# A change to a kernel

A Trainium2 kernel in raw Bass. Each change is traced through the code before it is run; then its result is given, and at the end why.

## The inputs

From the reference program:

~~~python
D_MODEL = 2048
BATCH = 1
SEQ = 1024
DEPTH = 1
CHUNK = 64
HEAD_DIM = 64
N_HEADS = 16
N_KV_HEADS = 2
GROUP = N_HEADS // N_KV_HEADS
ATTN_WIDTH = N_HEADS * HEAD_DIM
KV_WIDTH = N_KV_HEADS * HEAD_DIM
WINDOW = 128
WINDOW_CHUNKS = WINDOW // CHUNK
BAND = WINDOW_CHUNKS * CHUNK
N_BUCKETS = 32
MAX_DISTANCE = 128
CONV_WIDTH = D_MODEL // 2
CONV_K = 3
D_MIX = ATTN_WIDTH + CONV_WIDTH
SPLIT_SIZES = (ATTN_WIDTH, KV_WIDTH, KV_WIDTH, ATTN_WIDTH,
               CONV_WIDTH, CONV_WIDTH, CONV_WIDTH, CONV_WIDTH)
SPLIT_POINTS = tuple(int(s) for s in np.cumsum(SPLIT_SIZES)[:-1])
IN_COLS = int(sum(SPLIT_SIZES))
EPS = 1e-6
NEG = -1e30
kernel_name = "hymba_swa_sink_shortconv_t5bias"
_drawn_inputs = setup_inputs
def setup_inputs(seed: int = 0) -> dict:
    key = jax.random.key(seed)
    ks = jax.random.split(key, 9)
    f32 = jnp.float32
    x = jax.random.normal(ks[0], (BATCH, SEQ, D_MODEL), f32)
    norm_w = 1.0 + 0.02 * jax.random.normal(ks[1], (DEPTH, D_MODEL), f32)
    w_in = jax.random.normal(ks[2], (DEPTH, D_MODEL, IN_COLS), f32) * D_MODEL ** -0.5
    sinks = jax.random.normal(ks[3], (DEPTH, N_HEADS), f32)
    conv_w = jax.random.normal(ks[4], (DEPTH, CONV_K, CONV_WIDTH), f32) * CONV_K ** -0.5
    conv_b = 0.01 * jax.random.normal(ks[5], (DEPTH, CONV_WIDTH), f32)
    w_out = jax.random.normal(ks[6], (DEPTH, D_MIX, D_MODEL), f32) * D_MIX ** -0.5
    rel_bias = 0.5 * jax.random.normal(ks[7], (N_BUCKETS, N_HEADS), f32)
    final_norm_w = 1.0 + 0.02 * jax.random.normal(ks[8], (D_MODEL,), f32)
    return {"x": x, "norm_w": norm_w, "w_in": w_in, "sinks": sinks,
            "conv_w": conv_w, "conv_b": conv_b, "w_out": w_out,
            "rel_bias": rel_bias, "final_norm_w": final_norm_w}
def setup_inputs(seed=0):
    import zlib
    import numpy as np
    out = dict(_drawn_inputs(seed))
    spreads = {}
    factors = {'norm_w': 3.449, 'sinks': 64.0, 'conv_b': 61.587, 'final_norm_w': 8.186, 'rel_bias': 5.706}
    for name, (base, spread) in spreads.items():
        noise = np.random.default_rng([zlib.crc32(name.encode()), seed]).standard_normal(out[name].shape)
        drawn = base * np.exp(spread * noise) if base else spread * noise
        out[name] = __import__('jax').numpy.asarray(drawn.astype(out[name].dtype))
    for name, factor in factors.items():
        out[name] = (out[name] * factor).astype(out[name].dtype)
    return out
~~~

## The kernel

This version passes the check below. Parts that the changes do not touch are left out, as marked.

~~~python
import math
from contextlib import ExitStack
import numpy as np
import concourse.bass as bass
from concourse import mybir
F32 = mybir.dt.float32
F32R = mybir.dt.float32r
ALU = mybir.AluOpType
ACT = mybir.ActivationFunctionType
AX_X = mybir.AxisListType.X
P = 128
D = 2048
# ... lines 13 to 29 left out
N = 512
ST = S // P
KT = D // P
HK = KT // 2
QP = HK // 2
# ... lines 35 to 41 left out
GATES, QKV, CONV0, OUT0, OUT1 = 0, 1, 2, 6, 7
BLOCKS = 8
ORDER = [(2, 1, 3, 6, 7, 5, 4)] + [(2, 1, 6, 7, 5, 3, 4)] * 5 + [(1, 2, 3, 6, 7, 5, 4), (2, 1, 6, 7, 5, 3, 4)]
AT = [{p: i for i, p in enumerate(o)} for o in ORDER]
ON_CHIP = (GATES, OUT0)
# ... lines 47 to 49 left out
LEN = 7 * QP
STEPS = BLOCKS * LEN
# ... lines 52 to 58 left out
def at(b, p, q=0):
    return b * LEN + AT[b][p] * QP + q
def place(n):
    return n // LEN, ORDER[n // LEN][n % LEN // QP], n % QP
# ... lines 63 to 66 left out
def tiles_done(b, p, t):
    return sum(7 * (w - 1) for w in WIDE[:b]) + AT[b][p] * (WIDE[b] - 1) + t + 1
BANK, BANK_BEFORE = {}, {}
def _banks():
    held, free, loose = {}, [0, 1, 2, 3, 4, 5], []
    for b in range(BLOCKS):
# ... lines 73 to 78 left out
        for p in ORDER[b]:
            if (b, p) == (GATES, 3):
# ... lines 81 to 109 left out
def _slots():
    holder, loads, stores = {}, {}, {}
    for n in range(STEPS):
# ... lines 113 to 147 left out
def build(nc, x, norm_w, w_in, sinks, conv_w, conv_b, w_out, rel_bias, final_norm_w, one_hot, out):
    ctx = ExitStack()
    with ctx:
        def sem(name):
            return ctx.enter_context(nc.semaphore(name))
        def sb(name, shape, offset, dt=F32):
            return nc.alloc_sbuf_tensor_at(name, shape, dt, offset=16512 + offset)[(slice(None),) * len(shape)]
# ... lines 155 to 161 left out
        raw = sb("raw", [P, 2, KT, N], 0)
# ... lines 163 to 183 left out
        xw = sb("xw", [P, 2, 2, HK, P], Z + 32 * KB, F32R)
# ... lines 185 to 203 left out
        y_back = [z[:, 0, 0:HK, :].rearrange("p (t a) c -> p t (a c)", t=4),
                  z[:, 0, HK:, :].rearrange("p (t a) c -> p t (a c)", t=4)]
# ... lines 206 to 236 left out
        s1_ready = sem("s1_ready")
        s2_ready = sem("s2_ready")
        s3_ready = sem("s3_ready")
        s4_ready = sem("s4_ready")
# ... lines 241 to 245 left out
        w_lo_ready = sem("w_lo_ready")
# ... lines 247 to 335 left out
        def wait_raw(engine, b, c, q):
            parts = sum(2 if CONV0 <= i < OUT0 else 1 for i in range(b + 1))
            engine.wait_ge(raw_loaded[8 * c + q], 16 * parts)
        block = ctx.enter_context(nc.Block())
        @block.sync
        def _(sp):
            def load_raw(b, c, j):
                k = slice(2 * j, 2 * j + 2)
                if b > 0:
                    p = {(0, 0): 7, (0, 1): 3, (1, 0): 5, (1, 1): 4}[c, j // QP]
                    sp.wait_ge(w_lo_ready, at(b - 1, p, j % QP) + 1)
                if b == GATES:
# ... lines 348 to 350 left out
                elif b < OUT0:
                    m = b - CONV0
                    for r in range(2):
                        op = sp.dma_start(raw[:, c, k, r * 2 * P:(r + 1) * 2 * P],
# ... lines 355 to 361 left out
                sp.dma_start(raw[:, c, k, :], src).then_inc(raw_loaded[8 * c + j], 16)
            def load_more(c, h):
                if (c, h) == (0, 0):
                    sp.wait_ge(x_lo_ready, x_index(at(GATES, 7, QP - 1), 1) + 1)
                sp.dma_start(x_raw[:, c, h * HK:(h + 1) * HK, :],
                             w_in_v[:, h * HK:(h + 1) * HK, K_ROW + c * P:K_ROW + (c + 1) * P]
                             ).then_inc(more_loaded[2 * c + h], 16)
            def load_x(n):
                b, p, q = place(n)
                made = GATES if b < OUT0 else OUT0
# ... lines 372 to 375 left out
                if x_pair(n) > 1 and n - (made + 1) * LEN < 2:
                    sp.wait_ge(x_lo_ready, x_index(at(made, 6, QP - 1), 1) + 1)
                    sp.wait_ge(t3_ready, QP * (1 if made == GATES else 2))
                    sp.wait_ge(t4_ready, QP * (1 if made == GATES else 2))
                for i in range(2):
                    k, turn = S_TURN[at(made, p, q), i]
# ... lines 382 to 384 left out
                sp.dma_start(to.rearrange("p i a c -> p (i a c)").bitcast(F32),
                             x_park[0 if made == GATES else 1, at(made, p, q) % LEN].rearrange("p i c -> p (i c)")
# ... lines 387 to 427 left out
            def load_qk(u):
# ... lines 429 to 431 left out
                for c in range(2):
                    half = slice(c * HEAD, (c + 1) * HEAD)
# ... lines 434 to 457 left out
            def load_mix(h, j):
                k = slice(2 * j, 2 * j + 2)
                sp.wait_ge(o_stored, 16 * UNITS)
                if j >= QP:
                    sp.wait_ge(conv_stored[h], 16 * (j - QP + 1))
                if (h, j // QP) == (1, 0):
                    sp.wait_ge(conv_step, conv_count(OUT0 - 1, 20))
                if (h, j // QP) == (1, 1):
# ... lines 466 to 505 left out
            for j in (4, 5, 6, 7, 0, 1):
                load_raw(GATES, 0, j)
            for n in range(-3, STEPS):
                if n + 3 < STEPS and (n + 3) // LEN not in ON_CHIP and n + 3 >= LEN:
# ... lines 510 to 519 left out
                b, p, q = place(n)
                i = AT[b][p]
                if b == GATES and n < 2:
                    load_x_tile(6 + n)
                    load_raw(GATES, 0, 2 + n)
                if b == GATES and 2 <= n < 6:
                    load_raw(GATES, 1, n - 2)
                    load_raw(GATES, 1, QP + n - 2)
                for quarter in range(4):
# ... lines 529 to 539 left out
                    if b == GATES:
# ... lines 541 to 561 left out
                    elif b < OUT0:
                        if b == CONV0 and (i, q, quarter) == (0, 1, 0):
                            store_qkv(3, 1, 0)
                            load_bias()
                            load_qk(0)
                            load_v(0)
                        if b > CONV0 and (i, q, quarter) == (0, 0, 2):
                            store_conv(b - 1, 1)
                        if b > CONV0 and (i, q, quarter) == (0, 2, 2):
                            store_conv(b - 1, 0)
                        if b == OUT0 - 1 and quarter == 2:
                            if i == 5:
                                load_mix(0, q)
                            if i == 6 and q < 3:
                                load_mix(0, QP + q)
                    elif b == OUT0:
                        if (i, q, quarter) == (0, 0, 2):
                            store_conv(b - 1, 1)
                        if (i, q, quarter) == (0, 2, 2):
                            store_conv(b - 1, 0)
                            for j in range(4, 7):
                                load_mix(1, j)
                            load_mix(0, 7)
                        if (i, q, quarter) == (0, 3, 2):
                            load_mix(1, 7)
                            for j in range(4):
                                load_mix(1, j)
                        if (i, q, quarter) == (3, 0, 0):
                            store_y(0, 0, 0)
                        if (i, q, quarter) == (6, 3, 2):
                            store_y(1, 1, 1)
                    elif b == OUT1:
                        if (i, q, quarter) == (0, 0, 3):
                            store_y(2, 0, 1)
                        if (i, q, quarter) == (0, 3, 0):
                            store_y(3, 1, 0)
                        if (i, q, quarter) == (1, 0, 0):
                            load_final_row()
                            load_back(0)
                            load_back(1)
                if n + 2 < STEPS:
                    b, p, q = place(n + 2)
                    if b + 1 < BLOCKS:
                        if p == 3:
                            load_raw(b + 1, 0, QP + q)
                        elif p == 7:
                            load_raw(b + 1, 0, q)
                        elif p == 5:
                            load_raw(b + 1, 1, q)
                        elif p == 4:
                            load_raw(b + 1, 1, QP + q)
                for l in (2 * n + 3, 2 * n + 4):
                    if 0 <= l < 2 * STEPS and l // (2 * LEN) in ON_CHIP and (l >= 3):
                        store_x(l // 2, l % 2)
            for h in (1, 0):
                for t in range(4):
                    store_out(h, t)
            sp.wait_ge(out_stored, 16 * 3 * ST)
        @block.gpsimd
        def _(pool):
            pool.memset(ident[:, :], 0.0).then_inc(ident_zero, 1)
            pool.memset(minus_half, -0.5).then_inc(minus_half_ready, 1)
            pool.wait_ge(ident_zero, 1)
            pool.affine_select(out=ident[:, :], in_=ident[:, :], compare_op=ALU.not_equal, fill=1.0, base=0,
                               pattern=[[-1, P]], channel_multiplier=1).then_inc(ident_ready, 1)
            pool.wait_ge(minus_half_ready, 1)
# ... lines 628 to 651 stand in the diff
                pool.wait_ge(more_loaded[2], 16)
                pool.wait_ge(more_loaded[3], 16)
                pool.tensor_tensor(a21, a21, a22, ALU.add).then_inc(more_s_ready, 1)
            def more_s2():
                pool.wait_ge(more_lo_ready, AT[QKV][1] + 1)
                pool.wait_ge(more_s_ready, 1)
                pool.tensor_tensor(a11, a21, a11, ALU.subtract).then_inc(more_s_ready, 1)
            def more_s4():
                pool.wait_ge(more_lo_ready, AT[QKV][2] + 1)
                pool.wait_ge(more_s_ready, 2)
                pool.tensor_tensor(a12, a12, a11, ALU.subtract).then_inc(more_s_ready, 1)
            def more_s3():
                pool.wait_ge(more_lo_ready, AT[QKV][6] + 1)
                pool.wait_ge(more_s_ready, 3)
                pool.tensor_tensor(a11, a22, a11, ALU.subtract).then_inc(more_s_ready, 1)
            def add_resid(b, i):
                c, h = ((0, 0), (1, 1), (0, 1), (1, 0))[i]
                if i == 0:
                    pool.wait_ge(sum_ready, sum_count(b, ORDER[b][1], 3))
                elif i == 3:
                    pool.wait_ge(copy_ready, copy_count(b, 7, 3))
                    pool.wait_ge(sum_ready, sum_count(b, 5, 3))
                else:
                    pool.wait_ge(sum_ready, sum_count(b, 3 if i == 2 and b == OUT1 else 5, 3))
                d0 = ((b - OUT0) * 2 + c) * N
                pool.dma_start(e[:, i, :, :], x_v[:, h * 4:h * 4 + 4, d0:d0 + N], accum_op=ALU.add
                               ).then_inc(resid_added[i], 16)
            def weight_y(t):
                pool.wait_ge(final_row_loaded, 16)
                pool.wait_ge(y_back_loaded[0], 16)
                pool.tensor_tensor(y_back[0][:, t, :], y_back[0][:, t, :], final_row[:, 0:2 * N], ALU.mult
                                   ).then_inc(y_weighted, 1)
                pool.wait_ge(y_squared, 16 + t + 1)
                pool.tensor_tensor(e[:, 0, t, :], e[:, 0, t, :], final_row[:, 2 * N:3 * N], ALU.mult
                                   ).then_inc(y_weighted, 1)
            def y_inv_std(i):
                tile = (4 + i) % 8
                pool.wait_ge(y_var_ready, i + 1)
                pool.tensor_tensor(y_rstd[:, tile:tile + 1], y_var[:, tile:tile + 1], minus_half, ALU.pow
                                   ).then_inc(y_rstd_ready, 1)
            for t in range(4):
                x_inv_std(t)
# ... lines 694 to 719 stand in the diff
                    elif (i, q) == (1, 3):
                        more_s2()
                    elif (i, q) == (2, 0):
                        more_s4()
                    elif (i, q) == (3, 1):
                        more_s3()
                if n < OUT0 * LEN:
                    continue
                b, p, q = place(n)
                i = AT[b][p]
                if (i, q) == (2, 0):
                    add_resid(b, 0)
                if b == OUT0:
                    if (i, q) == (6, 0):
                        for j in (1, 2, 3):
                            add_resid(b, j)
                else:
                    if (i, q) == (5, 0):
                        add_resid(b, 3)
                        add_resid(b, 1)
                        for t in range(4):
                            weight_y(t)
                    if (i, q) == (6, 0):
                        add_resid(b, 2)
            for i in range(ST):
                y_inv_std(i)
        @block.scalar
        def _(act):
            def w_hi(n):
                b, p, q = place(n)
                c, h = W_HOME[p]
# ... lines 751 to 763 stand in the diff
                act.activation(w_ring[:, n % NW, :, 0, :], raw[:, c, k:k + 2, :], ACT.Copy).then_inc(w_hi_ready, 1)
            def x_hi(n, i):
                b, p, q = place(n)
                h, k = X_HOME[p]
                kt16 = k * HK + 2 * q + i
                made = 0 if b == GATES else 1
                if p in (1, 2, 3):
                    if b == GATES:
                        act.wait_ge(hn_ready, PLACED_AT[4 * h + 3, kt16 // 4] + 1)
                    else:
                        act.wait_ge(mix_loaded[8 * h + kt16 // 2], 16)
                elif p == 6:
                    act.wait_ge(t2_ready, QP * made + q + 1)
                elif p == 7:
                    act.wait_ge(t3_ready, QP * made + q + 1)
                elif p == 5:
                    act.wait_ge(t1_ready, QP * made + q + 1)
                else:
                    act.wait_ge(t4_ready, QP * made + q + 1)
                for was, j in X_BEFORE[n, i]:
                    act.wait_ge(step_done, was + 1)
                    if was // LEN in ON_CHIP:
                        act.wait_ge(x_stored[S_TURN[was, j][0]], S_TURN[was, j][1])
                act.activation(x_halves(n)[i][:, 0, :], z[:, h, kt16, :], ACT.Copy).then_inc(x_hi_ready, 1)
            def square_x(t):
                act.wait_ge(x_tile_loaded[t % 4], 16 * (t // 4 + 1))
                if t >= 1:
                    act.wait_ge(x_squared, t)
                act.activation(square, x_tile[t % 4].rearrange("p (a c) -> p a c", c=P), ACT.Square,
                               accum_out=x_ssq[:, t:t + 1]).then_inc(x_squared, 1)
            def copy_out(b, p, t):
                to = (0, 2, 3)[COPIED[b].index(p)]
                if t == 0:
                    if to == 0:
                        if b == GATES:
                            act.wait_ge(x_turned, PLACED_AT[4, 1] + 1)
                        elif b == QKV:
                            act.wait_ge(gate_ready, 8)
                            act.wait_ge(gate_stored[0], 16)
                        elif b == CONV0:
                            act.wait_ge(qkv_stored, 16 * 4)
                        elif b <= OUT0:
                            act.wait_ge(conv_step, conv_count(b - 1, 17))
                        else:
                            act.wait_ge(y_stored[0], 16)
                    elif to == 2:
                        if b == GATES:
                            act.wait_ge(x_turned, PLACED_AT[6, 1] + 1)
                        elif b == QKV:
                            act.wait_ge(gate_stored[2], 16)
                        elif b == CONV0:
                            act.wait_ge(qkv_stored, 16 * 12)
                        elif b <= OUT0:
                            act.wait_ge(conv_step, conv_count(b - 1, 20))
                        else:
                            act.wait_ge(y_stored[2], 16)
                    else:
                        if b == GATES:
                            act.wait_ge(x_turned, PLACED_AT[7, 1] + 1)
                        elif b == QKV:
                            act.wait_ge(gate_stored[3], 16)
                        elif b == CONV0:
                            act.wait_ge(qkv_stored, 16 * 16)
# ... lines 827 to 832 left out
                else:
                    act.wait_ge(step_done, at(b, p, QP - 1) + 1)
                act.activation(e_tile(b, to, t), banks[:, BANK[b, p, t], :], ACT.Copy).then_inc(copy_ready, 1)
            def tanh_gate(i, half):
                to = (1, 0, 0, 0)[i]
                p = (ORDER[GATES][1], 5, 5, 4)[i]
                act.wait_ge(sum_ready, sum_count(GATES, p, 3))
# ... lines 840 to 845 left out
                pair = slice(2 * half, 2 * half + 2)
                act.activation(e[:, to, pair, :], e[:, i, pair, :], ACT.Tanh, scale=0.5).then_inc(gate_tanh, 1)
            def more_hi(p):
                i = AT[QKV][p]
# ... lines 850 to 860 left out
                if i >= 2:
                    act.wait_ge(step_done, at(QKV, ORDER[QKV][i - 2], QP - 1) + 1)
                act.activation(xw[:, i % 2, 0, :, :], x_raw[:, c, h * HK:(h + 1) * HK, :], ACT.Copy
# ... lines 864 to 890 left out
            def move_o_lo(u):
                act.wait_ge(pv_done, u + 1)
                for par in range(2):
                    rows, other = (slice(i * HEAD, (i + 1) * HEAD) for i in (par, 1 - par))
# ... lines 895 to 930 left out
            for n in range(STEPS):
                b, p, q = place(n)
                i = AT[b][p]
                for quarter in range(4):
                    if q == QP - 1 and quarter > 0 and p in COPIED[b]:
                        copy_out(b, p, quarter - 1)
                    if quarter == 0 and n > 0 and q == 0:
                        was_b, was_p, _ = place(n - 1)
# ... lines 939 to 951 left out
                    if quarter == 0:
                        l = 2 * n + 3
                        if l < 2 * STEPS and l // (2 * LEN) in ON_CHIP:
                            x_hi(l // 2, l % 2)
                        if n + 2 < STEPS:
                            w_hi(n + 2)
                        l += 1
                        if l < 2 * STEPS and l // (2 * LEN) in ON_CHIP:
# ... lines 960 to 962 left out
                    if quarter == 2 and q == QP - 2:
                        if b == QKV and i < 6:
                            more_hi(ORDER[QKV][i + 1])
                        if b == GATES and i == 6:
                            more_hi(ORDER[QKV][0])
                    if b == GATES:
# ... lines 969 to 971 left out
                            tanh_gate(1, quarter // 2)
                        if (i, q) == (6, 2) and quarter in (0, 1):
                            tanh_gate(2, quarter)
                    elif b == QKV:
                        if (i, q) == (0, 0) and quarter in (1, 3):
                            tanh_gate(3, quarter // 2)
                        if (i, q, quarter) == (2, 0, 1):
                            qkv_hi(0)
                        if (i, q, quarter) == (5, 0, 1):
                            qkv_hi(1)
                        if (i, q, quarter) == (6, 0, 1):
                            qkv_hi(2)
                    elif b <= OUT0:
                        if b == CONV0 and (i, q, quarter) == (0, 0, 1):
                            qkv_hi(3)
                        if b > CONV0 and (i, q, quarter) == (0, 0, 1):
                            tanh_conv(b - 1, 0)
                        if b < OUT0 and (i, q, quarter) == (5, 0, 2):
                            tanh_conv(b, 1)
                    if b >= OUT0:
                        if i == 2 and q == 2:
                            square_y(b, 0, quarter)
                        if b == OUT0 and i == 6 and q == 2:
                            square_y(b, 1, quarter)
                        if b == OUT1 and i == 0 and q == 0:
                            square_y(OUT0, 2, quarter)
                        if b == OUT1 and i == 0 and q == 1:
                            square_y(OUT0, 3, quarter)
                        if b == OUT1 and i == 5 and q == 2:
                            square_y(b, 1, quarter)
                        if b == OUT1 and i == 6 and q == 2:
                            square_y(b, 2, quarter)
            for t in range(4):
                square_y(OUT1, 3, t)
                scale_y(t)
        @block.vector
        def _(dve):
            def w_lo(n):
                b, p, q = place(n)
                c, h = W_HOME[p]
                k = h * HK + 2 * q
                dve.wait_ge(w_hi_ready, n + 1)
                dve.tensor_tensor(w_ring[:, n % NW, :, 1, :], raw[:, c, k:k + 2, :], w_ring[:, n % NW, :, 0, :],
                                  ALU.subtract).then_inc(w_lo_ready, 1)
            def x_lo(n, i):
                b, p, q = place(n)
                h, k = X_HOME[p]
                half = x_halves(n)[i]
                dve.wait_ge(x_hi_ready, x_index(n, i) + 1)
                dve.tensor_tensor(half[:, 1, :], z[:, h, k * HK + 2 * q + i, :], half[:, 0, :], ALU.subtract
                                  ).then_inc(x_lo_ready, 1)
            def x_variance(t):
                dve.wait_ge(x_squared, t + 1)
                dve.tensor_scalar(x_var[:, t:t + 1], x_ssq[:, t:t + 1], 1.0 / D, EPS, ALU.mult, ALU.add
                                  ).then_inc(x_var_ready, 1)
            def scale_x(t):
                dve.wait_ge(x_rstd_ready, t + 1)
                dve.tensor_scalar(x_tile[t % 4], x_tile[t % 4], x_rstd[:, t:t + 1], None, ALU.mult).then_inc(x_normed, 1)
            def place_hn(t, g):
                i = PLACED_AT[t, g]
                if (t, g) == (7, 2):
                    dve.wait_ge(x_squared, ST)
                dve.wait_ge(x_turned, i + 1)
                dve.tensor_tensor(z[:, t // 4, 4 * g:4 * g + 4, t % 4 * P:(t % 4 + 1) * P],
# ... lines 1036 to 1041 stand in the diff
                    dve.wait_ge(hn_ready, PLACED_AT[7, q // 2] + 1)
                else:
                    dve.wait_ge(mix_loaded[q], 16)
                    dve.wait_ge(mix_loaded[8 + q], 16)
                dve.tensor_tensor(z[:, 1, k, :], z[:, 1, k, :], z[:, 0, k, :], ALU.subtract).then_inc(t1_ready, 1)
            def t2(b, q):
                k, high = slice(2 * q, 2 * q + 2), slice(HK + 2 * q, HK + 2 * q + 2)
                dve.wait_ge(x_lo_ready, x_index(at(b, 3, q), 1) + 1)
                dve.wait_ge(t1_ready, (QP if b == OUT0 else 0) + q + 1)
                dve.tensor_tensor(z[:, 1, high, :], z[:, 1, high, :], z[:, 1, k, :], ALU.subtract).then_inc(t2_ready, 1)
            def t3(b, q):
                k, high = slice(2 * q, 2 * q + 2), slice(HK + 2 * q, HK + 2 * q + 2)
                dve.wait_ge(x_lo_ready, x_index(at(b, 1, q), 1) + 1)
                dve.wait_ge(t2_ready, (QP if b == OUT0 else 0) + q + 1)
                dve.tensor_tensor(z[:, 0, k, :], z[:, 1, high, :], z[:, 0, k, :], ALU.subtract).then_inc(t3_ready, 1)
            def t4(b, q):
                high = slice(HK + 2 * q, HK + 2 * q + 2)
                dve.wait_ge(x_lo_ready, x_index(at(b, 2, q), 1) + 1)
                dve.wait_ge(t2_ready, (QP if b == OUT0 else 0) + q + 1)
                dve.tensor_tensor(z[:, 0, high, :], z[:, 1, high, :], z[:, 0, high, :], ALU.subtract).then_inc(t4_ready, 1)
            def sums(b, p, t):
                if t == 0 and p == 5:
                    if b == QKV:
                        dve.wait_ge(gate_stored[1], 16)
                    elif b == CONV0:
                        dve.wait_ge(qkv_stored, 16 * 8)
                    elif CONV0 < b <= OUT0:
                        dve.wait_ge(conv_stored[1], 16 * (b - CONV0))
                    elif b == OUT1:
                        dve.wait_ge(y_stored[1], 16)
                if b == OUT1 and p == 4 and t == 3:
                    dve.wait_ge(step_done, STEPS - TAIL + 1)
                elif t < WIDE[b] - 1:
                    dve.wait_ge(tile_done, tiles_done(b, p, t))
                else:
                    dve.wait_ge(step_done, at(b, p, QP - 1) + 1)
                ps = banks[:, BANK[b, p, t], :]
                e0, e1, e2, e3 = (e_tile(b, i, t) for i in range(4))
                if p in (1, 2):
                    dve.wait_ge(copy_ready, copy_count(b, ORDER[b][0], t))
                    dve.tensor_tensor(e0, e0, ps, ALU.add).then_inc(sum_ready, 1)
                elif p == 6:
                    dve.wait_ge(copy_ready, copy_count(b, 3, t))
                    dve.tensor_tensor(e2, e2, ps, ALU.add).then_inc(sum_ready, 1)
                elif p == 5 and b in ON_CHIP:
                    dve.wait_ge(copy_ready, copy_count(b, 7, t))
                    dve.tensor_tensor(e1, e3, ps, ALU.add)
                    dve.wait_ge(sum_ready, sum_count(b, 6, t))
                    dve.tensor_tensor(e2, e2, ps, ALU.add).then_inc(sum_ready, 1)
                elif p == 5:
                    dve.wait_ge(copy_ready, copy_count(b, 7, t))
                    dve.tensor_tensor(e1, e3, ps, ALU.add).then_inc(sum_ready, 1)
                elif p == 3:
                    dve.wait_ge(copy_ready, copy_count(b, 6, t))
                    dve.tensor_tensor(e2, e2, ps, ALU.add).then_inc(sum_ready, 1)
                else:
                    dve.wait_ge(sum_ready, sum_count(b, 5, t))
                    if b >= OUT0:
                        dve.wait_ge(resid_added[3], 16 * (b - OUT0 + 1))
                    dve.tensor_tensor(e3, e3, ps, ALU.subtract).then_inc(sum_ready, 1)
            def silu_gate(i, half):
                at_tanh = (1, 0, 0, 0)[i]
                pair = slice(2 * half, 2 * half + 2)
                dve.wait_ge(gate_tanh, 2 * i + half + 1)
                dve.scalar_tensor_tensor(out=e[:, i, pair, :], in0=e[:, at_tanh, pair, :], scalar=1.0,
                                         in1=e[:, i, pair, :], op0=ALU.add, op1=ALU.mult).then_inc(gate_ready, 1)
            def more_lo(p):
                i = AT[QKV][p]
                c, h = W_HOME[p]
                dve.wait_ge(more_hi_ready, i + 1)
                dve.tensor_tensor(xw[:, i % 2, 1, :, :], x_raw[:, c, h * HK:(h + 1) * HK, :], xw[:, i % 2, 0, :, :],
                                  ALU.subtract).then_inc(more_lo_ready, 1)
            def qkv_lo(i):
                dve.wait_ge(qkv_hi_ready, 2 * i + 2)
                dve.tensor_tensor(e[:, i, :, :].bitcast(F32R), e[:, i, :, :], stage[:, :, :], ALU.subtract
                                  ).then_inc(qkv_lo_ready, 1)
                dve.tensor_tensor(e_more[:, i, :].bitcast(F32R), e_more[:, i, :], stage_more[:, :], ALU.subtract
# ... lines 1119 to 1125 left out
            def attention_setup():
# ... lines 1127 to 1131 left out
                for kv in range(KVH):
                    for par in range(2):
                        rows = slice(par * CHUNK, (par + 1) * CHUNK)
# ... lines 1135 to 1137 left out
            def shift_logits(u):
# ... lines 1139 to 1145 left out
                dve.scalar_tensor_tensor(out=logits[kv][:, :, lo:BAND], in0=logit_ps[:, :, 1, lo:],
                                         scalar=-SCALE, in1=bias[:, kv * PAIRS:(kv + 1) * PAIRS, lo:],
                                         op0=ALU.mult, op1=ALU.add).then_inc(logits_read, 1)
                dve.wait_ge(logits_read, u * 2 + 1)
                dve.scalar_tensor_tensor(out=logits[kv][:, :, lo:BAND], in0=logit_ps[:, :, 0, lo:],
                                         scalar=-SCALE, in1=logits[kv][:, :, lo:BAND],
                                         op0=ALU.mult, op1=ALU.add).then_inc(logits_read, 1)
# ... lines 1153 to 1166 left out
            def turn_p_lo(u):
                dve.wait_ge(pt_hi_ready, u + 1)
                dve.tensor_tensor(pt_lo[:, :], pt_ps, pt_hi[:, :], ALU.subtract).then_inc(pt_lo_ready, 1)
            def gate_output(u):
# ... lines 1171 to 1173 left out
                for par in range(2):
                    rows = slice(par * HEAD, (par + 1) * HEAD)
                    op = dve.tensor_tensor(o_mix[rows, :, :], o_ps[rows, par, :, :], o_lo[rows, :, :], ALU.add)
# ... lines 1177 to 1188 left out
            def conv_taps(b, h, taps_now):
                first = 9 if h else 2
                for tap in taps_now:
                    for g in range(2):
# ... lines 1193 to 1197 left out
                        if tap == 2:
                            dve.tensor_scalar(y, u, taps[:, 2, col:col + 1], taps[:, 3, col:col + 1],
                                              ALU.mult, ALU.add).then_inc(conv_step, 1)
                        else:
                            dve.scalar_tensor_tensor(out=y, in0=u, scalar=taps[:, tap, col:col + 1], in1=y,
                                                     op0=ALU.mult, op1=ALU.add).then_inc(conv_step, 1)
            def conv_mix(b, h):
# ... lines 1205 to 1208 left out
                dve.scalar_tensor_tensor(out=gate, in0=at_tanh, scalar=1.0, in1=gate, op0=ALU.add, op1=ALU.mult
# ... lines 1210 to 1215 left out
            def y_variance(i):
                tile = (4 + i) % 8
                dve.wait_ge(y_squared, (16 + 12 if i < 4 else 16 + 12 + i - 3))
                dve.tensor_reduce(y_ssq[:, tile:tile + 1], ssq[:, tile, :], AX_X, ALU.add).then_inc(y_ssq_ready, 1)
                dve.wait_ge(y_ssq_ready, i + 1)
                dve.tensor_scalar(y_var[:, tile:tile + 1], y_ssq[:, tile:tile + 1], 1.0 / D, EPS, ALU.mult, ALU.add
# ... lines 1222 to 1238 left out
            dve.tensor_copy(cols[:, :], banks[:, 7, 0:(TAPS + 1) * GROUPS + KT]).then_inc(cols_ready, 1)
            dve.wait_ge(cols_ready, 1)
            x_variance(0)
            scale_x(0)
            for t in range(4):
                if t < 3:
                    x_variance(t + 1)
                place_hn(t, 2)
                if t < 3:
                    scale_x(t + 1)
                place_hn(t, 3)
            w_lo(0)
            x_lo(0, 0)
            x_lo(0, 1)
            for t in range(2):
                for g in range(2):
                    place_hn(t, g)
            w_lo(1)
            x_lo(1, 0)
            for n in range(STEPS):
                b, p, q = place(n)
                i = AT[b][p]
                for quarter in range(4):
                    if q == QP - 1 and quarter > 0 and p in ADDED[b] and not (b == OUT1 and p == 4):
                        sums(b, p, quarter - 1)
                    if quarter == 0 and n > 0 and q == 0:
                        was_b, was_p, _ = place(n - 1)
                        if was_p in ADDED[was_b]:
                            for t in range(3, WIDE[was_b]):
                                sums(was_b, was_p, t)
                    if quarter == 0:
                        l = 2 * n + 3
                        if l < 2 * STEPS and l // (2 * LEN) in ON_CHIP:
                            x_lo(l // 2, l % 2)
                    u, o = unit_at(n, quarter)
                    if 0 <= u < UNITS:
                        if o == 1:
                            shift_logits(u)
                        elif o == 4:
                            normalise(u)
                        elif o == 9:
                            turn_p_lo(u)
                    if o == 2 and 0 < u <= UNITS:
                        gate_output(u - 1)
                    if quarter == 1:
                        if n + 2 < STEPS:
                            w_lo(n + 2)
                        l = 2 * n + 4
                        if l < 2 * STEPS and l // (2 * LEN) in ON_CHIP:
                            x_lo(l // 2, l % 2)
                    if b == GATES:
                        if n == 0 and quarter == 2:
                            for t in (2, 3):
                                for g in range(2):
                                    place_hn(t, g)
                        if 1 <= n < 5 and quarter == 3:
                            x_variance(3 + n)
                        if 2 <= n < 6:
                            if quarter == 0:
                                scale_x(2 + n)
                            elif quarter == 2:
                                place_hn(2 + n, 2)
                                place_hn(2 + n, 3)
# ... lines 1302 to 1307 stand in the diff
                        if first <= l < first + QP:
                            t1(b, l - first)
                        if 7 <= l < 7 + QP:
                            t2(b, l - 7)
                        if 10 <= l < 10 + QP:
                            t3(b, l - 10)
                        if 14 <= l < 14 + QP:
                            t4(b, l - 14)
                    if quarter == 3 and q == QP - 2:
                        if b == QKV and i < 6:
                            more_lo(ORDER[QKV][i + 1])
                        if b == GATES and i == 6:
                            more_lo(ORDER[QKV][0])
                    if b == GATES:
                        if (i, q) == (2, 1) and quarter in (1, 3):
                            silu_gate(0, quarter // 2)
                        if (i, q) == (6, 0) and quarter in (2, 3):
                            silu_gate(1, quarter - 2)
                        if (i, q) == (6, 2) and quarter in (1, 2):
                            silu_gate(2, quarter - 1)
                    elif b == QKV:
                        if (i, q) == (0, 0) and quarter in (2, 3):
                            silu_gate(3, quarter - 2)
                        if (i, q, quarter) == (0, 1, 2):
                            relative_table()
                        if (i, q, quarter) == (2, 0, 3):
                            qkv_lo(0)
                        if (i, q, quarter) == (5, 0, 3):
                            qkv_lo(1)
                        if (i, q, quarter) == (6, 0, 3):
                            qkv_lo(2)
                    elif b <= OUT0:
                        if b == CONV0 and (i, q, quarter) == (0, 0, 3):
                            qkv_lo(3)
                        if b == CONV0 and (i, q, quarter) == (0, 2, 2):
                            attention_setup()
                        if b > CONV0 and (i, q, quarter) == (0, 0, 3):
                            conv_mix(b - 1, 0)
                        if b < OUT0:
                            if (i, q, quarter) == (2, 0, 2):
                                conv_u(b, 0)
                            if (i, q) == (2, 1) and quarter in (1, 2, 3):
                                conv_taps(b, 0, (3 - quarter,))
                            if (i, q, quarter) == (6, 0, 1):
                                conv_u(b, 1)
                            if (i, q) == (6, 0) and quarter in (2, 3):
                                conv_taps(b, 1, (4 - quarter,))
                            if (i, q, quarter) == (6, 1, 0):
                                conv_taps(b, 1, (0,))
                            if (i, q, quarter) == (6, 1, 2):
                                conv_mix(b, 1)
                    if b == OUT1 and (i, q) == (6, 2) and quarter == 3:
                        for j in range(4):
                            y_variance(j)
            for t in range(4):
                finish_1(t)
            for t in range(4):
                sums(OUT1, 4, t)
                y_variance(4 + t)
                finish_0(t)
        @block.tensor
        def _(pe):
            def turn_x(t, g):
# ... lines 1371 to 1393 left out
            def product(b, p, kt, t, n):
                bank = banks[:, BANK[b, p, t], :]
                w, a = w_ring[:, n % NW, kt % 2, :, :], x_halves(n)[kt % 2]
                goes_on = p in (6, 7) or (p == 3 and b not in ON_CHIP)
                first = kt == 0 and not goes_on
                for i, (wi, xi) in enumerate(((0, 0), (0, 1), (1, 0))):
# ... lines 1400 to 1403 left out
                    else:
                        left, right = xw[:, AT[b][p] % 2, wi, kt, :], a[:, xi, :]
                    op = pe.matmul(bank, left, right, start=(first and i == 0), stop=(kt == HK - 1 and i == 2),
                                   skip_group_check=goes_on)
                return op
            def wait_operands(n):
                b, p, q = place(n)
                pe.wait_ge(w_lo_ready, n + 1)
# ... lines 1412 to 1415 left out
                if b == QKV and q == 0:
                    pe.wait_ge(more_lo_ready, AT[b][p] + 1)
# ... lines 1418 to 1452 left out
            def extras(n, quarter):
# ... lines 1454 to 1463 left out
                if (n, quarter) == (QKV * LEN + 1, 0):
                    pe.wait_ge(rel_loaded, 32)
                    pe.wait_ge(sum_ready, sum_count(GATES, 4, 3))
# ... lines 1467 to 1482 left out
            for n in range(STEPS - TAIL):
                b, p, q = place(n)
                for t in range(WIDE[b]):
# ... lines 1486 to 1491 left out
                    for kt in (2 * q, 2 * q + 1):
                        op = product(b, p, kt, t, n)
                    if q == QP - 1 and t < WIDE[b] - 1:
                        op.then_inc(tile_done, 1)
                op.then_inc(step_done, 1)
            for n in range(STEPS - TAIL, STEPS):
                wait_operands(n)
            for t in range(4):
                for n in range(STEPS - TAIL, STEPS):
                    q = place(n)[2]
                    for kt in (2 * q, 2 * q + 1):
                        op = product(OUT1, 4, kt, t, n)
# ... lines 1504 to 1521 left out
~~~

## The check

Each version is built for the chip and then run in the instruction-level simulator with its race detector on. The run must end, and the outputs must be finite and agree with the reference within bounds. A version can fail by a data race, a semaphore race, a deadlock, NaN or inf, wrong values, a read of memory that it has not written, or a refusal by the build. The simulator fills memory that was never written with NaN and refuses most reads of bytes that still belong to an earlier tile. The race detector takes semaphore waits and drains, with what follows from them, as order. Queue order serves between TensorE's matmuls and transposes, except in the row-tile case below; on another engine it does not order a compute instruction's write after an earlier compute instruction's read, whatever the distance. It also counts as data races, when nothing orders them, two engines on one PSUM bank and 32-partition quadrant, reads included; two matmuls from different row tiles of one tiling mode into one bank and quadrant; and two Pool instructions in which different Q7 cores both read or both write the same 16 partitions, the cores being counted from each operand's start partition. A wait on an engine's compute instruction covers its earlier compute instructions. Most reads of SBUF or PSUM bytes last written under another tensor's name are refused, padding included.

## Change 1, to the kernel above

~~~diff
--- before.py
+++ after.py
@@ -628,24 +628,6 @@
             def x_inv_std(t):
                 pool.wait_ge(x_var_ready, t + 1)
                 pool.tensor_tensor(x_rstd[:, t:t + 1], x_var[:, t:t + 1], minus_half, ALU.pow).then_inc(x_rstd_ready, 1)
-            def s1(b, kt):
-                wait_raw(pool, b, 1, kt // 2)
-                wait_raw(pool, b, 1, QP + kt // 2)
-                pool.tensor_tensor(raw[:, 1, kt, :], raw[:, 1, kt, :], raw[:, 1, HK + kt, :], ALU.add).then_inc(s1_ready, 1)
-            def s2(b, kt):
-                pool.wait_ge(w_lo_ready, at(b, 1, kt // 2) + 1)
-                pool.wait_ge(s1_ready, 8 * b + kt + 1)
-                pool.tensor_tensor(raw[:, 0, kt, :], raw[:, 1, kt, :], raw[:, 0, kt, :], ALU.subtract).then_inc(s2_ready, 1)
-            def s4(b, kt):
-                pool.wait_ge(w_lo_ready, at(b, 2, kt // 2) + 1)
-                pool.wait_ge(s2_ready, 8 * b + kt + 1)
-                pool.tensor_tensor(raw[:, 0, HK + kt, :], raw[:, 0, HK + kt, :], raw[:, 0, kt, :], ALU.subtract
-                                   ).then_inc(s4_ready, 1)
-            def s3(b, kt):
-                pool.wait_ge(w_lo_ready, at(b, 6, kt // 2) + 1)
-                pool.wait_ge(s4_ready, 8 * b + kt + 1)
-                pool.tensor_tensor(raw[:, 0, kt, :], raw[:, 1, HK + kt, :], raw[:, 0, kt, :], ALU.subtract
-                                   ).then_inc(s3_ready, 1)
             a11, a12 = x_raw[:, 0, 0:HK, :], x_raw[:, 0, HK:, :]
             a21, a22 = x_raw[:, 1, 0:HK, :], x_raw[:, 1, HK:, :]
             def more_s1():
@@ -694,26 +676,8 @@
             for n in range(-2, STEPS):
                 if 0 <= n < 4:
                     x_inv_std(4 + n)
-                if 2 <= n < 6:
-                    for kt in (2 * n - 4, 2 * n - 3):
-                        s1(GATES, kt)
-                        s2(GATES, kt)
-                elif 6 <= n < 10:
-                    for kt in (2 * n - 12, 2 * n - 11):
-                        s4(GATES, kt)
                 b, p, q = place(n + 2) if n + 2 < STEPS else (BLOCKS, 0, 0)
                 i = AT[b][p] if b < BLOCKS else 0
-                if GATES < b < BLOCKS:
-                    for kt in (2 * q, 2 * q + 1):
-                        if i == 0:
-                            s1(b, kt)
-                        if p == 1:
-                            s2(b, kt)
-                        if i == 1:
-                            s4(b, kt)
-                if p == 6:
-                    for kt in (2 * q, 2 * q + 1):
-                        s3(b, kt)
                 if b == QKV:
                     if (i, q) == (0, 2):
                         more_s1()
@@ -751,13 +715,13 @@
                 if p in (1, 2, 4):
                     wait_raw(act, b, c, h * QP + q)
                 if p == 3:
-                    act.wait_ge(s4_ready, 8 * b + 2 * q + 2)
+                    act.wait_ge(s4_ready, QP * b + q + 1)
                 elif p == 6:
-                    act.wait_ge(s2_ready, 8 * b + 2 * q + 2)
+                    act.wait_ge(s2_ready, QP * b + q + 1)
                 elif p == 7:
-                    act.wait_ge(s3_ready, 8 * b + 2 * q + 2)
+                    act.wait_ge(s3_ready, QP * b + q + 1)
                 elif p == 5:
-                    act.wait_ge(s1_ready, 8 * b + 2 * q + 2)
+                    act.wait_ge(s1_ready, QP * b + q + 1)
                 if n >= NW:
                     act.wait_ge(step_done, n - NW + 1)
                 k = h * HK + 2 * q
@@ -1036,6 +1000,26 @@
                                   banks[:, TURN_BANKS[i], :].rearrange("p (k s) -> p k s", k=4),
                                   norm_col[:, 4 * g:4 * g + 4].unsqueeze(2).to_broadcast([P, 4, P]), ALU.mult
                                   ).then_inc(hn_ready, 1)
+            def s1(b, q):
+                k, high = slice(2 * q, 2 * q + 2), slice(HK + 2 * q, HK + 2 * q + 2)
+                wait_raw(dve, b, 1, q)
+                wait_raw(dve, b, 1, QP + q)
+                dve.tensor_tensor(raw[:, 1, k, :], raw[:, 1, k, :], raw[:, 1, high, :], ALU.add).then_inc(s1_ready, 1)
+            def s2(b, q):
+                k = slice(2 * q, 2 * q + 2)
+                dve.wait_ge(w_lo_ready, at(b, 1, q) + 1)
+                dve.wait_ge(s1_ready, QP * b + q + 1)
+                dve.tensor_tensor(raw[:, 0, k, :], raw[:, 1, k, :], raw[:, 0, k, :], ALU.subtract).then_inc(s2_ready, 1)
+            def s4(b, q):
+                k, high = slice(2 * q, 2 * q + 2), slice(HK + 2 * q, HK + 2 * q + 2)
+                dve.wait_ge(w_lo_ready, at(b, 2, q) + 1)
+                dve.wait_ge(s2_ready, QP * b + q + 1)
+                dve.tensor_tensor(raw[:, 0, high, :], raw[:, 0, high, :], raw[:, 0, k, :], ALU.subtract).then_inc(s4_ready, 1)
+            def s3(b, q):
+                k, high = slice(2 * q, 2 * q + 2), slice(HK + 2 * q, HK + 2 * q + 2)
+                dve.wait_ge(w_lo_ready, at(b, 6, q) + 1)
+                dve.wait_ge(s4_ready, QP * b + q + 1)
+                dve.tensor_tensor(raw[:, 0, k, :], raw[:, 1, high, :], raw[:, 0, k, :], ALU.subtract).then_inc(s3_ready, 1)
             def t1(b, q):
                 k = slice(2 * q, 2 * q + 2)
                 if b == GATES:
@@ -1302,6 +1286,22 @@
                         if 3 <= n < 7 and quarter == 0:
                             place_hn(1 + n, 0)
                             place_hn(1 + n, 1)
+                    if quarter == 2:
+                        if 2 <= n < 6:
+                            s1(GATES, n - 2)
+                            s2(GATES, n - 2)
+                        elif 6 <= n < 10:
+                            s4(GATES, n - 6)
+                        wb, wp, wq = place(n + 2) if n + 2 < STEPS else (BLOCKS, 0, 0)
+                        if GATES < wb < BLOCKS:
+                            if AT[wb][wp] == 0:
+                                s1(wb, wq)
+                            if wp == 1:
+                                s2(wb, wq)
+                            if AT[wb][wp] == 1:
+                                s4(wb, wq)
+                        if wp == 6:
+                            s3(wb, wq)
                     if b in ON_CHIP and quarter == 2:
                         l = n % LEN
                         first = 6 if b == GATES else 5
~~~

### Trace

**Step 1. The diff, hunk by hunk.**
- Hunk 1 removes Pool's `s1`, `s2`, `s4`, `s3`. They worked one `kt` at a time on `raw` and incremented `s1_ready`..`s4_ready`, 8 per block.
- Hunk 2 removes their calls from the Pool loop. The `more_*` and `add_resid` calls stay.
- Hunk 3 changes the four ACT waits in `w_hi` from `8 * b + 2 * q + 2` to `QP * b + q + 1`.
- Hunk 4 defines the four functions on the Vector queue, each over two `kt` slices: `k` is 2q..2q+1, `high` is 8+2q..8+2q+1.
- Hunk 5 calls them in the Vector loop at `quarter == 2`, after the quarter-1 work and before `t1`..`t4`.

**Step 2. Constants.** D = 2048, so KT = 16, HK = 8, QP = 4, LEN = 28, STEPS = 224. `ORDER[0]` is (2, 1, 3, 6, 7, 5, 4). In GATES, p=2 therefore takes steps 0..3, p=1 takes 4..7, p=3 takes 8..11, p=6 takes 12..15, p=7 takes 16..19, p=5 takes 20..23 and p=4 takes 24..27.

**Step 3. Do the new counts agree?** Each function now increments once per (b, q), in rising order, so `s1(b, q)` brings `s1_ready` to 4b+q+1. First: `s1(0,0)` gives 1. Middle: `s1(3,2)` gives 15. Last: `s1(7,3)` gives 32. The ACT waits ask for `QP * b + q + 1`, the same numbers. `.then_inc` is attached to the engine instruction itself, so it marks completion. The counts agree in the printed lines; whether a left-out line also waits on these semaphores cannot be seen.

**Step 4. Operands.** All are `raw` in SBUF, F32, shape [128, 2, 512], with both inputs starting at partition 0. ADD and SUBTRACT by `tensor_tensor` are ordinary Vector work, and no quadrant mismatch arises. The operands are legal.

**Step 5. Are the overwrites of `raw` ordered?** `s2` rewrites raw[:, 0, k] after `dve.wait_ge(w_lo_ready, at(b, 1, q) + 1)`. That `w_lo` itself waited for `w_hi_ready`, so both readers of the old bytes are done. `s4` reads the new raw[:, 0, k] after `s2_ready`. `s3` overwrites it after `w_lo_ready` for p=6 and after `s4_ready`. Each read-after-write on the same queue has a semaphore, which the Trainium skill's VectorE page requires because its pipeline drain does not make such reads safe. SP's reloads wait for `w_lo` of p=7, 3, 5 and 4, which come later on the same queue than the S operations touching those slices. No race appears.

**Step 6. `s1` and `s2` in GATES: can the Vector queue stall?** At n=2, quarter 1 issues `w_lo(4)`, for p=1, q=0. Its `w_hi(4)` waits for raw and, p being 1, for none of the S semaphores. Quarter 2 then issues `s1(0,0)`, waiting for raw pieces (1,0) and (1,4), which SP issues in its iteration 2. SP's visible stores at the end of iteration 1 are `store_x(2,1)` and `store_x(3,0)`; the matching `x_lo` calls stand in Vector step 1, quarters 0 and 1, before this point. `s2(0,0)` needs `w_lo_ready` ≥ at(0,1,0)+1 = 5, supplied by the `w_lo(4)` just issued. At n=5, `s2(0,3)` needs 8, supplied by `w_lo(7)` at quarter 1. This part advances.

**Step 7. `s4` in GATES.** The question is whether `s4(GATES, n - 6)` at n=6..9, quarter 2, comes before its consumer. The consumer is p=3, steps 8..11.
- ACT, step 6, quarter 0: `w_hi(n + 2)` is `w_hi(8)`, and place(8) = (0, 3, 0). With p == 3 it executes `act.wait_ge(s4_ready, QP * b + q + 1)`, which is s4_ready ≥ 1.
- Vector, step 6, quarter 1: `if n + 2 < STEPS: w_lo(n + 2)` issues `w_lo(8)`, whose first line is `dve.wait_ge(w_hi_ready, n + 1)` with n=8, so w_hi_ready ≥ 9.
- Vector, step 6, quarter 2: `elif 6 <= n < 10: s4(GATES, n - 6)` issues `s4(GATES, 0)`, the only instruction that takes s4_ready to 1.

`w_hi_ready` gains one per `w_hi`, and calls 0..7 take it to 8 at most. The ninth is `w_hi(8)`, blocked for s4_ready. `s4(GATES, 0)` stands behind `w_lo(8)` on the Vector queue, blocked for w_hi_ready 9. Each waits for the other.

**Step 8. Can anything break the cycle?** Another increment of `s4_ready` would: the only other printed `s4` calls are under `GATES < wb < BLOCKS`, first met at n=26 or later and on the same stuck queue. A reordering would: the Trainium skill's PSUM page says the ScalarE and VectorE queues are strict FIFO. An earlier issue of `s4(GATES, 0)` would: the setup before the loop calls no `s4`, and iterations 0..5 call no `s4`. In the removed code, `s4` sat on Pool's own queue, behind no `w_lo(8)`; the move created the cycle.

**Step 9. Remaining places.**
- In blocks with b > 0, `s4` is issued when `AT[wb][wp] == 1`, at local steps 2..5. The p=3 `w_lo` comes at local step 6 at the earliest (OUT0, where p=3 is third), so there is no cycle.
- `s2` at p=1 precedes p=6 everywhere. In OUT0, where p=1 comes first, `s1` is issued just before `s2` in the same step.
- `s3` for q=0 is issued one whole product (4 steps) before `w_lo` of p=7.
- In GATES, `s3(0,0)` at n=10 needs `w_lo(12)`, which stands at quarter 1 of that step, in order.

Only the GATES `s4` stands too late.

**Step 10. Weighing.** Steps 3 to 6 close. Step 7 holds on every schedule, since it rests on semaphore values and queue order alone, and it is met at step 6 of 224. No race or wrong value was found before it. The forecast is that ACT stays at `w_hi(8)`, Vector stays at `w_lo(8)`, TensorE stops for want of operands, and the run ends as a deadlock.

Verdict before the run: it deadlocks (chance of passing: 2 in 100).

### Result

The version deadlocked.

~~~text
DeadlockException: Deadlock detected!
simulate(): machine quiescent with 7 timeline(s) still parked — deadlock:
  Core 0: ACT waits for DVE, DVE waits for ACT.
  Core 0: ACT is stuck at I-2098 (EventSemaphore, just before kernel.py:728): s4_ready (Sem135) is 0 and must be >= 1. DVE I-4134 (TensorTensor, kernel.py:1017) would add 1, but comes 3 instructions after I-4129, where DVE is stuck; 31 more instructions would add to it.
  Core 0: DVE is stuck at I-4129 (TensorTensor, kernel.py:978): w_hi_ready (Sem140) is 8 and must be >= 9. ACT I-2099 (Activation, kernel.py:728) would add 1, but comes 1 instruction after I-2098, where ACT is stuck; 215 more instructions would add to it.
  Core 0: PL is stuck at I-1923 (EventSemaphore, just before kernel.py:636): more_loaded2 (Sem165) is 0 and must be >= 16. SP I-226 (DMACopy, kernel.py:366) would add 16, but comes 38 instructions after I-152, where SP is stuck.
  Core 0: PE is stuck at I-7005 (EventSemaphore, just before kernel.py:1406): w_lo_ready (Sem141) is 8 and must be >= 9. DVE I-4129 (TensorTensor, kernel.py:978) would add 1, but DVE is stuck at it; 215 more instructions would add to it.
  Core 0: SP is stuck at I-152 (DMACopy, kernel.py:362): w_lo_ready (Sem141) is 8 and must be >= 9. DVE I-4129 (TensorTensor, kernel.py:978) would add 1, but DVE is stuck at it; 215 more instructions would add to it.
~~~

## Trying a fix

Step 7 found it: ACT's `w_hi(8)` wants s4_ready 1 (now 0), and DVE's `w_lo(8)` wants w_hi_ready 9 (now 8), ahead of `s4(GATES, 0)`. The repair must issue that `s4` before `w_lo(8)`; behind `s2(GATES, n - 2)` its operands are ready. PL, PE and SP only follow.

~~~diff
--- before.py
+++ after.py
@@ -1291,6 +1291,5 @@
                             s1(GATES, n - 2)
                             s2(GATES, n - 2)
-                        elif 6 <= n < 10:
-                            s4(GATES, n - 6)
+                            s4(GATES, n - 2)
                         wb, wp, wq = place(n + 2) if n + 2 < STEPS else (BLOCKS, 0, 0)
                         if GATES < wb < BLOCKS:
~~~

`s4(GATES, q)` now runs at steps 2 to 5. It needs w_lo_ready q + 1, given by step 1, and s2_ready q + 1 from the line above. The counts stay 1 to 4, its readers of p=3 come later, and SP reloads that half only after `w_lo(8 + q)`. The remaining risk is a later block where `s1` waits on Vector for a raw load that SP holds behind left-out waits; this looks small. Chance of passing: 88 in 100.

The patched version passed the check.

The pass confirms that the circular wait is gone and that no left-out wait stops the later blocks. It does not show behaviour on a chip, where the patched version was not run. The patch cures the fault: all four operations stay on the Vector queue, and no wait is added. Each GATES `s4` call now stands four steps earlier. The printed lines show no other place to mend.

## Why change 1 failed

The deciding rule is that the ScalarE and VectorE queues are strict FIFO, which the Trainium skill's PSUM page states. An instruction that is ready cannot pass an earlier one whose wait is unmet. The waits themselves are in the code.

In the original kernel `s4` ran on Pool's queue, behind no `w_lo`. A chip would hang too (not run).

The trace in hindsight. One reason in step 5 is false: it says that the `w_lo` of p=3 comes later on the queue than the S operations on its slices, but in GATES `w_lo(8)`, which is p=3, comes ahead of `s4(GATES, 0)`, as step 7 itself says. Its finding of no race there does not hang on that, since `w_lo(8)` waits for `w_hi(8)` and that waits for `s4_ready`. Step 7 decided the case, and step 8 closed the escapes, since no other printed `s4` call comes before n = 26.

The failing result settles that the Vector queue gets through loop steps 0 to 5, as step 6 of the trace argued for `s1` and `s2`: `w_lo_ready` reached 8 and Vector is stuck only at `w_lo(8)`, behind `s2(GATES, 3)`, the last of them. The pass of the patched version supports step 9 for the later blocks, whose schedule the patch leaves alone, and the counts of step 3, for which that step noted that left-out waits could not be seen.

To carry over. When work moves onto a strict-FIFO queue that also holds a consumer of another engine's result, check on every trip, and in each block's own order, that the moved producer is issued before any instruction on that queue which waits, directly or through other engines, for it.
